# A change to a kernel

A Trainium2 kernel in Tile for eight cores. Each change is traced through the code before it is run; then its result is given, and at the end why.

## The inputs

From the reference program:

~~~python
D_MODEL = 1024
BATCH = 1
SEQ = 256
DEPTH = 2
GRID_W = 64
CTX_LEN = 256
HEAD_DIM = 128
FNET_GROUPS = 4
FNET_GROUP_DIM = 64
FNET_WIDTH = FNET_GROUPS * FNET_GROUP_DIM
GQA_Q_HEADS = 6
GQA_KV_HEADS = 2
GQA_GROUP = GQA_Q_HEADS // GQA_KV_HEADS
AB_IN_WIDTH = FNET_WIDTH + (GQA_Q_HEADS + 2 * GQA_KV_HEADS) * HEAD_DIM
AB_OUT_WIDTH = FNET_WIDTH + GQA_Q_HEADS * HEAD_DIM
ROPE_THETA = 10000.0
Q_BLOCK = 128
NA_HEADS = 8
NA_WIDTH = NA_HEADS * HEAD_DIM
NA_KH = 8
NA_KW = 16
NA_ROWS_PER_BLOCK = Q_BLOCK // GRID_W
NEG_INF = -1e30
N_EXPERTS = 64
TOP_K = 8
EXPERT_DIM = 256
SHARED_DIM = 256
ROUTE_SCALE = 2.5
MOE_BLOCK = 128
DN_ALPHA = (2 * DEPTH) ** 0.25
DN_BETA = (8 * DEPTH) ** -0.25
N_EVEN = (DEPTH + 1) // 2
N_ODD = DEPTH // 2
LN_EPS = 1e-6
RMS_EPS = 1e-6
kernel_name = "hybrid_fourier_gqa_natten_moe_deepnorm"
_drawn_inputs = setup_float32
def setup_float32(seed: int = 0) -> dict:
    key = jax.random.key(0)
    ks = iter(jax.random.split(key, 32))
    D = D_MODEL
    def nrm(shape, scale):
        return jax.random.normal(next(ks), shape, jnp.float32) * scale
    return {
        "x": nrm((BATCH, SEQ, D), 1.0),
        "c": nrm((BATCH, D), 1.0),
        "ctx": nrm((BATCH, CTX_LEN, D), 1.0),
        "c_ctx": nrm((D,), 1.0),
        "w_mod": nrm((DEPTH, D, 6 * D), 0.5 * D ** -0.5),
        "b_mod": nrm((DEPTH, 6 * D), 0.02),
        "ln1_g": 1.0 + nrm((DEPTH, D), 0.05),
        "ln1_b": nrm((DEPTH, D), 0.02),
        "ln2_g": 1.0 + nrm((DEPTH, D), 0.05),
        "ln2_b": nrm((DEPTH, D), 0.02),
        "ab_w_in": nrm((N_EVEN, D, AB_IN_WIDTH), D ** -0.5),
        "ab_w_fnet": nrm((N_EVEN, FNET_GROUPS, FNET_GROUP_DIM, FNET_GROUP_DIM), FNET_GROUP_DIM ** -0.5),
        "ab_q_norm": 1.0 + nrm((N_EVEN, HEAD_DIM), 0.05),
        "ab_k_norm": 1.0 + nrm((N_EVEN, HEAD_DIM), 0.05),
        "ab_w_out": nrm((N_EVEN, AB_OUT_WIDTH, D), AB_OUT_WIDTH ** -0.5 * DN_BETA),
        "na_w_in": nrm((N_ODD, D, 3 * NA_WIDTH), D ** -0.5),
        "na_rpb": nrm((N_ODD, NA_HEADS, 2 * NA_KH - 1, 2 * NA_KW - 1), 0.5),
        "na_w_out": nrm((N_ODD, NA_WIDTH, D), NA_WIDTH ** -0.5 * DN_BETA),
        "moe_w_router": nrm((DEPTH, D, N_EXPERTS), D ** -0.5),
        "moe_bias": nrm((DEPTH, N_EXPERTS), 0.01),
        "moe_w_gate": nrm((DEPTH, N_EXPERTS, D, EXPERT_DIM), D ** -0.5),
        "moe_w_up": nrm((DEPTH, N_EXPERTS, D, EXPERT_DIM), D ** -0.5),
        "moe_w_down": nrm((DEPTH, N_EXPERTS, EXPERT_DIM, D), EXPERT_DIM ** -0.5 * DN_BETA),
        "sh_w_gate": nrm((DEPTH, D, SHARED_DIM), D ** -0.5),
        "sh_w_up": nrm((DEPTH, D, SHARED_DIM), D ** -0.5),
        "sh_w_down": nrm((DEPTH, SHARED_DIM, D), SHARED_DIM ** -0.5 * DN_BETA),
    }
def setup_float32(seed=0):
    import zlib
    import numpy as np
    out = dict(_drawn_inputs(seed))
    spreads = {}
    factors = {'ctx': 3.64, 'ab_q_norm': 8.0, 'ab_k_norm': 8.0, 'na_rpb': 8.0}
    for name, (base, spread) in spreads.items():
        noise = np.random.default_rng([zlib.crc32(name.encode()), seed]).standard_normal(out[name].shape)
        drawn = base * np.exp(spread * noise) if base else spread * noise
        out[name] = __import__('jax').numpy.asarray(drawn.astype(out[name].dtype))
    for name, factor in factors.items():
        out[name] = (out[name] * factor).astype(out[name].dtype)
    return out
def setup_inputs():
    return {k: jnp.asarray(v).astype(jnp.bfloat16) for k, v in setup_float32(0).items()}
~~~

## The kernel

This version passes the check below. Parts that the changes do not touch are left out, as marked.

~~~python
import numpy as np
import ml_dtypes
import concourse.bass as bass
import concourse.tile as tile
from concourse import mybir
F32 = mybir.dt.float32
BF = mybir.dt.bfloat16
I32 = mybir.dt.int32
U32 = mybir.dt.uint32
AF = mybir.ActivationFunctionType
OP = mybir.AluOpType
AX = mybir.AxisListType
RG = [list(range(8))]
CHUNK = 128
ALL8 = ("core_a", "core_b", "hbm")
ALPHA = float((2 * 2) ** 0.25)
SCALE = float(128 ** -0.5)
BF_NP = ml_dtypes.bfloat16
def input_shard_spec():
    return {
        "w_mod": (None, None, ALL8),
        "b_mod": (None, ALL8),
        "moe_w_gate": (None, ALL8, None, None),
        "moe_w_up": (None, ALL8, None, None),
        "moe_w_down": (None, ALL8, None, None),
        "na_rpb": (None, ALL8, None, None),
    }
# ... lines 28 to 65 left out
    inc = ((col[None] >= st[:, None]) & (col[None] < st[:, None] + 16)).astype(np.float32)
    m01 = np.concatenate([inc, inc], 0)
    t["mask"] = np.concatenate([m01, (m01 - 1) * 1e30], 1).astype(np.float32)
    slot = np.arange(1, 129, dtype=np.float32)
# ... lines 70 to 85 left out
def kernel(tc, ins, outs):
# ... lines 87 to 90 left out
    with ExitStack() as st:
        con = st.enter_context(tc.sbuf_pool(name="con", bufs=1))
        wpool = st.enter_context(tc.sbuf_pool(name="wpool", bufs=1))
# ... lines 94 to 96 left out
        wk = phase.enter_context(tc.sbuf_pool(name="wkA", bufs=1))
        wk2 = phase.enter_context(tc.sbuf_pool(name="wkA2", bufs=2))
        psp = st.enter_context(tc.psum_pool(name="psp", bufs=4))
        psg = st.enter_context(tc.psum_pool(name="psg", bufs=1))
        def PS(name="ps"):
            return psp.tile([128, 512], F32, tag="ps", name=name)
        def PSB(name="psb"):
            return psp.tile([128, 1024], BF, tag="ps", name=name)
        def T(shape, dt, name, pool=con, **kw):
            return pool.tile(shape, dt, name=name, **kw)
        mult, add, sub = OP.mult, OP.add, OP.subtract
        V, S, G, P = nc.vector, nc.scalar, nc.gpsimd, nc.tensor
        pid = nc.sync.partition_id()
        pid = nc.sync.snap(pid)
        def after(dma, inst):
            tc.add_manual_dep(dma.ins, inst.ins.name,
                              mybir.DependencyInfo(mybir.DependencyClass.Sync, mybir.DependencyReason.DATA),
                              reason="load order")
        chain, gates, deep = [], [None], [2]
        def bulk(dst, src, gate=None):
            d = nc.sync.dma_start(dst, src)
            if gate is not None:
                gates[0] = gate
            if gates[0] is not None:
                after(d, gates[0])
            if len(chain) >= deep[0]:
                after(d, chain[-deep[0]])
            chain.append(d)
            return d
        vec = T([96, 128], BF, "vec")
        V.memset(vec[:], 0.0)
        ident = T([128, 128], BF, "ident")
# ... lines 129 to 132 left out
        wgu = wpool.tile([128, 8, 4096], BF, name="wgu")
        wdn = wpool.tile([128, 8, 2, 1024], BF, name="wdn")
        def guslot(i, shape):
            a, b = shape[1], int(np.prod(shape[2:]))
            v = wgu[:, i, 0:a * b]
            if len(shape) == 3:
                return v.rearrange("p (a b) -> p a b", a=a)
            return v.rearrange("p (a b c) -> p a b c", a=a, b=shape[2])
# ... lines 141 to 145 left out
        xo = wpool.tile([64, 1024], BF, tag="sdn", name="xo", bufs=1)
# ... lines 147 to 159 left out
        iota = T([128, 128], BF, "iota")
        rtab = T([128, 4, 8, 4], BF, "rtab")
# ... lines 162 to 165 left out
        one1 = T([128, 128], BF, "one1")
        V.memset(one1[:], 1.0)
        hdram = [nc.dram_tensor(f"hrows{l}", [8, 64 // (l + 1), 1024], BF) for l in range(2)]
        ydram = [[nc.dram_tensor(f"yrows{l}_{i}", [512 // (l + 1) + 128, 1024], BF) for i in range(2)] for l in range(2)]
        stk = [T([128, 64], BF, "stk0"), T([64, 32], BF, "stk1")]
        wout = T([128, 8, 1024], BF, "wout", pool=wpool, tag="wout")
        wr = [T([128, 8, 64], BF, f"wr{l}") for l in range(2)]
        ebias = [T([64, 64], BF, f"eb{l}") for l in range(2)]
# ... lines 174 to 181 left out
        nc.sync.dma_start(win[2][:, 4:8], wsrc[:, 4:8, 1024:1536])
        def load_front(gate):
            nc.sync.dma_start(trig[:], tabs["trig"][bass.ds(pid * 128, 128), :].rearrange("p (c d) -> p c d", c=2))
            nc.sync.dma_start(perm[:], tabs["perm"][:, :])
            bulk(win[0][:], wsrc[:, :, 0:512], gate=gate)
            bulk(win[1][:], wsrc[:, :, 512:1024])
            nc.sync.dma_start(ft[:], tabs["ft"][bass.ds(pid * 64, 64), :].rearrange("p (c d) -> p c d", c=8))
            nc.sync.dma_start(bd[:], tabs["bd"][:, :].rearrange("p (c d) -> p c d", c=2))
            nc.sync.dma_start(wfn[:], ins["ab_w_fnet"][0].rearrange("(a g) c d -> (g c) a d", g=2))
        def load_attn(gate):
            deep[0] = 3
            zero_rows(0, 0, gate)
            wo = ins["ab_w_out"][0].rearrange("(k p) n -> p k n", p=128)
            for q in range(4):
                bulk(wout[:, 2 * q:2 * q + 2], wo[:, 2 * q:2 * q + 2])
            for l in range(2):
                nc.sync.dma_start(wr[l][:], ins["moe_w_router"][l].rearrange("(k p) n -> p k n", p=128))
                nc.sync.dma_start(ebias[l][:], ins["moe_bias"][l:l + 1, :].broadcast_to([64, 64]))
            nc.sync.dma_start(iota[:], tabs["iota"][:, :])
            nc.sync.dma_start(rtab[:], tabs["rt"][:, :].rearrange("p (a b c) -> p a b c", a=4, b=8))
            nc.sync.dma_start(base[:], tabs["base"][:, :])
            nc.sync.dma_start(tri[:], tabs["tri"][:, :])
            nc.sync.dma_start(msk[:], tabs["mask"][:, :].rearrange("p (a b) -> p a b", a=2))
            nc.sync.dma_start(flip[:], tabs["flip"][:, :])
            rpb_t = ins["na_rpb"]
            for qr in range(4):
                ap = bass.AP(rpb_t[:].tensor, (7 - qr) * 31 - 48, [[1, 64], [31, 4], [1, 64]])
                nc.sync.dma_start(raw[(qr % 2) * 64:(qr % 2) * 64 + 64, qr // 2, :, :], ap)
        def zero_rows(l, i, gate=None):
            for h in range(2 // (l + 1)):
                bulk(ydram[l][i][h * 256:(h + 1) * 256, :].rearrange("(a p) d -> p a d", p=128),
                     zero[:].unsqueeze(1).broadcast_to([128, 2, 1024]), gate=gate if h == 0 else None)
        def load_shared(l, gate=None):
            gu = wpool.tile([128, 8, 2, 256], BF, tag="sgu", name=f"sgu{l}", bufs=1)
            bulk(gu[:, :, 0, :], ins["sh_w_gate"][l].rearrange("(k p) n -> p k n", p=128), gate=gate)
            bulk(gu[:, :, 1, :], ins["sh_w_up"][l].rearrange("(k p) n -> p k n", p=128))
            dn = wpool.tile([128, 2, 1024], BF, tag="sdn", bufs=1, name=f"sdn{l}")
            bulk(dn[:], ins["sh_w_down"][l].rearrange("(k p) n -> p k n", p=128))
            shw.append((gu, dn))
        def load_gu(l, e, gate=None):
            gu = guslot(e, [128, 8, 2, 256])
            bulk(gu[:, :, 0, :], ins["moe_w_gate"][l, e].rearrange("(k p) n -> p k n", p=128), gate=gate)
            bulk(gu[:, :, 1, :], ins["moe_w_up"][l, e].rearrange("(k p) n -> p k n", p=128))
            moe_w[l].append([gu, None])
        def load_dn(l, e):
            dn = wdn[:, e]
            bulk(dn[:], ins["moe_w_down"][l, e].rearrange("(k p) n -> p k n", p=128))
            moe_w[l][e][1] = dn
        gtiles = [psg.tile([128, 512], F32, tag=f"g{i}", name=f"g{i}") for i in range(2)]
        xtiles = [psg.tile([128, 512], F32, tag=f"x{i}", name=f"x{i}") for i in range(2)]
# ... lines 232 to 252 left out
        def lnvec(i, l):
            o = 16 + 16 * i + 8 * l
            return vT[:, o:o + 8]
        xoT = T([128, 8, 64], F32, "xoT")
        def x_transpose():
            ps = PSB("xops")
            for k in range(8):
                P.transpose(ps[:, k * 64:(k + 1) * 64], xo[:, k * 128:(k + 1) * 128], ident[0:64, 0:64])
            V.tensor_copy(xoT[:], ps[:, 0:512].rearrange("p (k t) -> p k t", k=8))
# ... lines 262 to 276 left out
        def mod_vecs(l, al):
            mv = T([128, 6, 8, 2], F32, f"mv{l}")
            V.tensor_copy(mv[:].rearrange("p v k s -> p (v k) s"), al[:].rearrange("p r m s -> p (r m) s"))
            V.tensor_scalar(mv[:, 1], mv[:, 1], 1.0, None, add)
            return mv
        def folded(l, mv, vi, i, li, name):
            G_ = T([128, 8, 2], F32, f"G{name}")
            B_ = T([128, 8, 2], F32, f"B{name}")
            V.tensor_tensor(G_[:], mv[:, vi + 1], lnvec(i, li).unsqueeze(2).broadcast_to([128, 8, 2]), mult)
            V.tensor_tensor(B_[:], mv[:, vi + 1], lnvec(i + 1, li).unsqueeze(2).broadcast_to([128, 8, 2]), mult)
            V.tensor_tensor(B_[:], B_[:], mv[:, vi], add)
            return G_, B_
# ... lines 289 to 291 left out
        with tc.collective(replica_groups=RG, shared_outs=[al0[:]], sems=1) as cc:
            (rv,) = cc.sems
            inc = cc.remote_dma_broadcast_einops(al0[:], mine0[:], remote_sem=rv, repeat="R p m s -> S p R m s")
            cc.wait_inc(rv, inc, acquire=[al0[:]])
        x_transpose()
        mv0 = mod_vecs(0, al0)
        def modulate(dst, srct, mv, n_s, w):
            for s in range(n_s):
                sl = slice(s * w, (s + 1) * w)
                tmp = wrk.tile([128, 8, w], F32, tag="modtmp", name="modtmp")
                V.tensor_tensor(tmp[:], srct[:, :, sl], mv[:, 1, :, s:s + 1].broadcast_to([128, 8, w]), mult)
                V.tensor_tensor(dst[:, :, sl], tmp[:], mv[:, 0, :, s:s + 1].broadcast_to([128, 8, w]), add)
# ... lines 304 to 307 left out
        def project(ps, heads):
            for i, h in enumerate(heads):
                c0 = 256 + 128 * h
                j, o = c0 // 512, c0 % 512
                for k in range(8):
                    P.matmul(ps[:, i * 64:(i + 1) * 64], lhsT=win[j][:, k, o:o + 128], rhs=hoT[:, k, :],
                             start=(k == 0), stop=(k == 7))
        def rope(psv, nh, gain, name):
            g = T([128, 2, nh, 32], F32, f"{name}g", pool=wk)
            V.tensor_scalar(g[:].rearrange("p s h t -> p h s t"), psv.rearrange("p h (s t) -> p h s t", s=2),
                            gain, None, mult)
            rp = PS("rot")
            P.matmul(rp[:, 0:nh * 32], lhsT=perm[:], rhs=g[:, 0], start=True, stop=True)
            t1 = T([128, nh, 32], F32, f"{name}t1", pool=wk)
            V.tensor_tensor(t1[:], rp[:, 0:nh * 32].rearrange("p (h t) -> p h t", h=nh),
                            trig[:, 1:2, :].broadcast_to([128, nh, 32]), mult)
            V.tensor_tensor(g[:, 0], g[:, 0], trig[:, 0:1, :].broadcast_to([128, nh, 32]), mult)
            return g, t1
# ... lines 326 to 344 left out
        kall = wpool.tile([128, 8, 2, 64], BF, tag="wm", name="kall", bufs=1)
        with tc.collective(replica_groups=RG, shared_outs=[kall[:]], sems=1) as cc:
            (rv,) = cc.sems
            inc = cc.remote_dma_broadcast_einops(kall[:], kown[:], remote_sem=rv, repeat="R p h t -> S p R h t")
            cc.wait_inc(rv, inc, acquire=[kall[:]])
        pvf = PS("pvf")
        for k in range(8):
# ... lines 352 to 357 left out
        vfa = wpool.tile([64, 8, 512], BF, tag="sgu", name="vfa", bufs=1)
        with tc.collective(replica_groups=RG, shared_outs=[vfa[:]], sems=1) as cc:
            (rv,) = cc.sems
            inc = cc.remote_dma_broadcast_einops(vfa[:], vfo[:], remote_sem=rv, repeat="R p c -> S p R c")
            cc.wait_inc(rv, inc, acquire=[vfa[:]])
        pq = PS("pq")
        project(pq, range(6))
# ... lines 365 to 416 left out
        for cc_ in range(2):
# ... lines 418 to 421 left out
            A = wk2.tile([128, 128], BF, tag="fA", name="fA")
# ... lines 423 to 428 left out
        def p_trans(i):
            pt = PSB("pt")
            for r in range(8):
                P.transpose(pt[0:64, r * 96:(r + 1) * 96], pbs[i][:, r, :], ident[0:96, 0:96])
            pts = wk2.tile([64, 8, 96], BF, tag="pts", name="pts")
            V.tensor_copy(pts[:], pt[0:64, 0:768].rearrange("p (a q) -> p a q", a=8))
            ptss.append(pts)
# ... lines 436 to 445 left out
        def softmax_rows(sview, np_, n, scale, last):
            mx = wk2.tile([128, 1], F32, tag="mx", name="mx")[0:np_]
            V.tensor_reduce(mx[:], sview, axis=AX.X, op=OP.max)
            nm = wk2.tile([128, 1], F32, tag="nm", name="nm")[0:np_]
            V.tensor_scalar(nm[:], mx[:], -scale, None, mult)
            sm = wk2.tile([128, 1], F32, tag="sm", name="sm")[0:np_]
            pe = wk2.tile([128, n], F32, tag=f"pe{n}", name="pe")[0:np_]
# ... lines 453 to 455 left out
            rsm = wk2.tile([128, 1], F32, tag="rsm", name="rsm")[0:np_]
            V.reciprocal(rsm[:], sm[:])
            pb_ = wk2.tile([128, n], BF, tag=f"pb{n}", name="pbf")[0:np_]
# ... lines 459 to 461 left out
        def keep_warm(n, behind):
            ps = PS("warmps")
            for _ in range(n):
                m = P.matmul(ps[:], lhsT=ident[:], rhs=zero[:, 0:512], start=True, stop=True)
                tc.add_manual_dep(m.ins, behind.ins.name, NoS, reason="order")
            return m
        def proj_out(w, oT_, nt):
            ps = PS("yps")
            pv = ps[:, 0:8 * nt].rearrange("p (k t) -> p k t", k=8)
            for dk in range(8):
                for c_ in range(8):
                    P.matmul(pv[:, dk, :], lhsT=w[:, c_, dk * 128:(dk + 1) * 128], rhs=oT_[:, c_, :],
                             start=(c_ == 0), stop=(c_ == 7))
            return pv
        def layernorm(yv, xres, mv, gi, nt, ns, nxt=None, wait=0):
            w = nt // ns
            z = wrk.tile([128, 8, nt], F32, tag=f"z{nt}", name="z", bufs=1)
# ... lines 479 to 482 left out
            zz = wrk.tile([128, 8, 2, nt], BF, tag=f"zz{nt}", name="zz", bufs=1)
# ... lines 484 to 490 left out
            mean = wrk.tile([128, nt], F32, tag=f"mean{nt}", name="mean", bufs=1)
            V.tensor_copy(mean[:], ps[:, 0:nt])
            var = wrk.tile([128, nt], F32, tag=f"var{nt}", name="var", bufs=1)
            V.tensor_tensor(var[:], mean[:], mean[:], mult)
            V.scalar_tensor_tensor(var[:], ps[:, nt:2 * nt], 1e-6, var[:], add, sub)
            rstd = wrk.tile([128, nt], F32, tag=f"rstd{nt}", name="rstd", bufs=1)
            V.tensor_scalar(var[:], var[:], 1e-6, None, OP.max)
            sd = wrk.tile([128, nt], F32, tag=f"sd{nt}", name="sd", bufs=1)
# ... lines 499 to 502 left out
            xn = wrk.tile([128, 8, nt], F32, tag=f"xn{nt}", name="xn", bufs=1)
# ... lines 504 to 506 left out
        def affine(dst, xn, g, b, nt, ns, eng=None):
            eng = eng or V
            w = nt // ns
            for s in range(ns):
                sl = slice(s * w, (s + 1) * w)
                tmp = wrk.tile([128, 8, w], F32, tag=f"aff{w}", name="aff", bufs=1)
                eng.tensor_tensor(tmp[:], xn[:, :, sl], g(s).broadcast_to([128, 8, w]), mult)
                eng.tensor_tensor(dst[:, :, sl], tmp[:], b(s).broadcast_to([128, 8, w]), add)
        def gather_tok(src, nt, name):
            al = T([128, 8, 8, nt], BF, name, pool=wk, tag="tok8")
            with tc.collective(replica_groups=RG, shared_outs=[al[:]], sems=1) as cc:
                (rv,) = cc.sems
                inc = cc.remote_dma_broadcast_einops(al[:], src[:], remote_sem=rv, repeat="R p k t -> S p R k t")
                cc.wait_inc(rv, inc, acquire=[al[:]])
            return al
        def moe(l, h2f, nt, more=None, tail_loads=None, done_hook=None, rs_hook=None):
            NT = 8 * nt
            NC = NT // 128
            h2 = T([128, 8, nt], BF, f"h2_{l}")
            V.tensor_copy(h2[:], h2f[:])
            lo = T([128, 8, nt], BF, f"h2lo{l}", pool=wk)
            V.tensor_tensor(lo[:], h2f[:], h2[:], sub)
            def shared():
                sgu = shw[l][0]
                pgs = PS("shg")
                for j in range(2):
                    for hc in range(2):
                        for k in range(8):
                            m = P.matmul(pgs[:, (2 * j + hc) * nt:(2 * j + hc + 1) * nt], lhsT=sgu[:, k, j, hc * 128:(hc + 1) * 128],
                                         rhs=h2[:, k, :], start=(k == 0), stop=(k == 7))
                if l == 0:
                    keep_warm(22, m)
                ssl = T([128, 2 * nt], BF, f"ssl{l}", pool=wk)
                S.activation(ssl[:], pgs[:, 0:2 * nt], AF.Silu)
                sact = T([128, 2, nt], BF, f"sact{l}", pool=wk)
                V.tensor_tensor(sact[:].rearrange("p a t -> p (a t)"), ssl[:], pgs[:, 2 * nt:4 * nt], mult)
                return sact
            ps = PSB("htp")
            for k in range(8):
                P.transpose(ps[0:nt, k * 128:(k + 1) * 128], h2[:, k, :], ident[:])
            htok = T([nt, 1024], BF, f"htok{l}", pool=wk)
            S.copy(htok[:], ps[0:nt, :])
            hd = hdram[l]
            ht = wpool.tile([128, NC, 1024], BF, tag="wm", name=f"ht{l}", bufs=1)
            gall = T([8, 8, nt], BF, f"gall{l}")
            with tc.collective(replica_groups=RG, shared_outs=[hd[:, :, :], gall[:]], sems=2) as cc:
# ... lines 553 to 580 left out
                V.tensor_copy(gT[:], ps[0:64, 0:nt])
                inc1 = cc.remote_dma_broadcast_einops(gall[:], gT[:], remote_sem=cc.sems[1], rearrange="R (S e) t -> S e R t")
                cc.wait_inc(cc.sems[0], inc0, acquire=[hd[:, :, :]])
                for c_ in range(NC):
                    (nc.scalar if l == 0 else G).dma_start(ht[:, c_, :], hd[:, :, :].rearrange("r t d -> (r t) d")[c_ * 128:(c_ + 1) * 128, :])
                cc.wait_inc(cc.sems[1], inc1, acquire=[gall[:]])
            gv = gall[:].rearrange("p r t -> p (r t)")
            pg_ = PSB("gaT")
            for c_ in range(NC):
                P.transpose(pg_[:, c_ * 8:(c_ + 1) * 8], gv[:, c_ * 128:(c_ + 1) * 128], ident[0:8, 0:8])
            pgv = pg_[:, 0:8 * NC].rearrange("p (a b) -> p a b", a=NC)
# ... lines 592 to 601 left out
            cps = PS("cnt")
            for c_ in range(NC):
                P.matmul(cps[:, 0:8], lhsT=one1[:], rhs=mk[:, c_, :], start=(c_ == 0), stop=(c_ == NC - 1))
            posT = T([128, NC, 8], F32, f"posT{l}", pool=wk)
            V.tensor_tensor(posT[:], pp[:, 0:8 * NC].rearrange("p (a b) -> p a b", a=NC), mk[:], mult)
            yds = ydram[l]
            def onehot(pos):
                A = wk2.tile([128, NC, 128], BF, tag="oneh", name="oneh", bufs=6)
                for c_ in range(NC):
                    V.tensor_scalar(A[:, c_, :], iota[:], pos(c_), None, OP.is_equal)
                return A
            def slots(ohs, rhss, name):
                n = len(ohs)
                pl = PS("pl")
                for j in range(n):
                    for c_ in range(NC):
                        P.matmul(pl[:, 4 * j:4 * j + 4], lhsT=ohs[j][:, c_, :], rhs=rhss[j](c_), start=(c_ == 0), stop=(c_ == NC - 1))
                lf = T([128, n, 4], F32, f"lf{name}", pool=wk)
                V.tensor_copy(lf[:].rearrange("p a b -> p (a b)"), pl[:, 0:4 * n])
                V.scalar_tensor_tensor(lf[:, :, 0], lf[:, :, 2], base[:, 2 * l + 1:2 * l + 2], lf[:, :, 0], mult, add)
                si = T([128, n], U32, f"si{name}", pool=wk)
                V.scalar_tensor_tensor(si[:], lf[:, :, 0], base[:, 2 * l:2 * l + 1], lf[:, :, 1], add, add)
                return [(si[:, j:j + 1], lf[:, j, 3:4]) for j in range(n)]
            def tr(A, reg=None):
                sh = (lambda a: a) if reg is None else (lambda a: a.shape_from_register(reg))
                for half in range(2):
                    for kk in range(4):
                        k = half * 4 + kk
                        for c_ in range(NC):
                            P.matmul(sh(xtiles[half][:, kk * 128:(kk + 1) * 128]), lhsT=ht[:, c_, k * 128:(k + 1) * 128],
                                     rhs=sh(A[:, c_, :]), start=(c_ == 0), stop=(c_ == NC - 1))
                xa = wk2.tile([128, 4, 128], BF, tag="xTa", name="xTa", bufs=2)
                xb = wk2.tile([128, 4, 128], BF, tag="xTb", name="xTb", bufs=2)
                S.copy(xa[:], xtiles[0][:].rearrange("p (k t) -> p k t", k=4))
                V.tensor_copy(xb[:], xtiles[1][:].rearrange("p (k t) -> p k t", k=4))
                return xa, xb
            for g_ in gtiles + xtiles if l == 0 else ():
                P.matmul(g_[:], lhsT=zero[0:1, 0:128], rhs=zero[0:1, 0:512], start=True, stop=True)
            def up(x, gu, reg=None):
                sh = (lambda a: a) if reg is None else (lambda a: a.shape_from_register(reg))
                pg = gtiles[len(acts) % 2]
                for j in range(2):
                    for hc in range(2):
                        o = (2 * j + hc) * 128
                        for k in range(8):
                            P.matmul(sh(pg[:, o:o + 128]), lhsT=gu[:, k, j, hc * 128:(hc + 1) * 128], rhs=sh(x[k // 4][:, k % 4, :]),
                                     start=(k == 0), stop=(k == 7))
                sl_ = wk2.tile([128, 256], BF, tag="silu", name="silu")
                S.activation(sl_[:], pg[:, 0:256], AF.Silu)
                act = wk2.tile([128, 2, 128], BF, tag="act", name="act")
                V.tensor_tensor(act[:].rearrange("p a t -> p (a t)"), sl_[:], pg[:, 256:512], mult)
                return act
            def down(act, dn, si, ga, yd):
                ob = wk2.tile([128, 1024], BF, tag="ob", name="ob", bufs=3)
                for half in range(2):
                    po = PS("dn")
                    for hc in range(2):
                        P.matmul(po[:], lhsT=act[:, hc, :], rhs=dn[:, hc, half * 512:(half + 1) * 512], start=(hc == 0), stop=(hc == 1))
                    if half == 0:
                        S.activation(ob[:, 0:512], po[:], AF.Copy, scale=ga)
                    else:
                        obs.append(V.tensor_scalar(ob[:, 512:1024], po[:], ga, None, mult))
                return G.indirect_dma_start(out=yd[:, :], out_offset=bass.IndirectOffsetOnAxis(si, 0),
                                     in_=ob[:], in_offset=None, compute_op=add)
            def overflow():
                flag = T([128, 1], F32, f"flag{l}", pool=wk)
                if l == 0:
                    V.scalar_tensor_tensor(flag[:], c8[:, 0:1], -float(CHUNK), c8[:, 1:2], add, OP.max)
                    V.tensor_scalar(flag[:], flag[:], CHUNK + 0.5, None, OP.is_gt)
                else:
                    V.tensor_scalar(flag[:], c8[:, 0:1], CHUNK + 0.5, None, OP.is_gt)
                flagi = T([1, 1], I32, f"flagi{l}", pool=wk)
                V.tensor_copy(flagi[:], flag[0:1, :])
                if l == 0:
                    xpos = T([128, 1], F32, f"xpos{l}", pool=wk)
                    V.tensor_scalar(xpos[:], ci8[:, 0:1], 1.0, None, add)
                    ohx = T([128, 1, 8], F32, f"ohx{l}", pool=wk)
                    V.tensor_scalar(ohx[:, 0, :], iota[:, 0:8], xpos[:], None, OP.is_equal)
                    t3 = T([128, NC, 8], F32, f"t3{l}", pool=wk)
                    V.tensor_tensor(t3[:], posT[:], ohx[:].broadcast_to([128, NC, 8]), mult)
                    posx = T([128, NC], F32, f"posx{l}", pool=wk)
                    V.tensor_reduce(posx[:], t3[:], axis=AX.X, op=add)
                    posxb = T([128, NC], F32, f"posxb{l}", pool=wk)
                    V.tensor_scalar(posxb[:], posx[:], -float(CHUNK), None, add)
                    V.tensor_tensor(t3[:], rtab[:, 0:NC, :, 3], ohx[:].broadcast_to([128, NC, 8]), mult)
                    V.tensor_reduce(posx[:], t3[:], axis=AX.X, op=add)
                    nfl = T([128, 1], F32, f"nfl{l}", pool=wk)
                    V.tensor_scalar(nfl[:], flag[:], -1.0, 1.0, mult, add)
                    rtx = T([128, NC, 4], BF, f"rtx{l}", pool=wk)
                    V.tensor_copy(rtx[:], rtab[:, 0:NC, 0, :])
                    V.tensor_scalar(rtx[:, :, 3], posx[:], nfl[:], None, mult)
                if l == 0:
                    return flagi, posxb, rtx
                return flagi, None, None
            lists, ohs, xts, acts, obs, scats = [], [], [], [], [], []
            NX = 9 - l
            cnt = T([128, 8], F32, f"cnt{l}", pool=wk)
            V.tensor_copy(cnt[:], cps[:, 0:8])
# ... lines 700 to 714 left out
            regs = [nc.tensor.shape_register(e) for e in range(NX)]
            for e in range(0, NX, 4):
                nc.tensor.move_shape(regs[e:e + 4], [[(1, n)] for n in ns_[e:e + 4]])
            def route(es):
                pos = [(lambda c_: posxb[:, c_:c_ + 1]) if e == 8 else (lambda c_, e=e: posT[:, c_, e:e + 1]) for e in es]
                cols = [(lambda c_: rtx[:, c_, :]) if e == 8 else (lambda c_, e=e: rtab[:, c_, e, :]) for e in es]
                new = [onehot(p) for p in pos]
                ohs.extend(new)
                return lambda: lists.extend(slots(new, cols, f"{l}_{es[0]}"))
            later = route((0, 1))
            xts.append(tr(ohs[0], regs[0]))
            xts.append(tr(ohs[1], regs[1]))
            later()
            flagi, posxb, rtx = overflow()
            if tail_loads is not None:
                tail_loads()
            wts = [tuple(w) for w in moe_w[l]]
            if l == 0:
                wts.append((wgu[:, bass.ds(xreg, 1), :].rearrange("p a (k j n) -> p (a k) j n", k=8, j=2),
# ... lines 734 to 736 left out
            def step(e):
                if e + 4 < NX and e % 2 == 0:
                    route(tuple(range(e + 4, min(e + 6, NX))))()
                if e + 2 < NX:
                    xts.append(tr(ohs[e + 2], regs[e + 2]))
                if e + 1 < NX:
                    acts.append(up(xts[e + 1], wts[e + 1][0], regs[e + 1]))
                if True:
                    scats[:] = [down(acts[e], wts[e][1], lists[e][0], lists[e][1], yds[e % 2])]
            for e in range(NX - 1):
                step(e)
            order = (1, 0) if l == 0 else (0, 1)
            rs = T([128, 8, 1024], BF, f"rs{l}", pool=wpool, tag="wout")[0:2 * nt]
            incs = {}
            def send(cc, i):
                incs[i] = cc.remote_dma_broadcast_einops(rs[i * nt:(i + 1) * nt], yds[i][0:NT, :], remote_sem=cc.sems[i],
                                                         rearrange="R (S t) d -> S t R d", sizes={"t": nt})
            with tc.collective(replica_groups=RG, shared_outs=[rs[:]], sems=2) as cc:
                step(NX - 1)
                if done_hook is not None:
                    done_hook(obs[-1])
                sact = shared()
                fl = nc.values_load(flagi[:], min_val=0, max_val=1)
                with tc.If(fl > 0):
                    with tc.For_i(0, 8) as ei:
# ... lines 762 to 765 left out
                        for ch in range(1, NT // CHUNK):
                            pf = wk2.tile([128, NC, 1], F32, tag="pf", name="pf", bufs=1)
                            V.tensor_scalar(pf[:], posT[:, :, bass.ds(ei, 1)], -float(CHUNK * ch), None, add)
                            rf = wk2.tile([128, NC, 4], BF, tag="rf", name="rf", bufs=1)
                            V.tensor_copy(rf[:], rtab[:, 0:NC, bass.ds(ei, 1), :].rearrange("p a b c -> p (a b) c"))
                            A = onehot(lambda c_: pf[:, c_, :])
                            ((si, ga),) = slots([A], [lambda c_: rf[:, c_, :]], f"{l}_f{ch}")
                            down(up(tr(A), guf), dnf, si, ga, yds[order[1]])
                ps = PS("rsum")
                P.matmul(ps[:, 0:8 * nt], lhsT=zero[0:1, 0:128], rhs=zero[0:1, 0:8 * nt], start=True, stop=False)
                for dk in range(8):
                    for hc in range(2):
                        sm_ = P.matmul(ps[:, dk * nt:(dk + 1) * nt], lhsT=shw[l][1][:, hc, dk * 128:(dk + 1) * 128],
                                       rhs=sact[:, hc, :], start=False, stop=False)
                n0 = len(nc.cur_bb.bb.instructions)
                for i in order:
                    send(cc, i)
                for ins_ in nc.cur_bb.bb.instructions[n0:]:
                    tc.add_manual_dep(ins_, scats[-1].ins.name,
                                      mybir.DependencyInfo(mybir.DependencyClass.NoSync, mybir.DependencyReason.SCHED_ONLY),
                                      reason="send order")
                for i in order:
                    cc.wait_inc(cc.sems[i], incs[i], acquire=[rs[i * nt:(i + 1) * nt]])
            S.activation(warm[:], rs[0:1, 0, 0:1], AF.Sqrt, scale=0.0)
            if l == 1:
                keep_warm(24, sm_)
# ... lines 792 to 802 left out
        for qc in range(2):
            bt = wk2.tile([128, 4, 64], F32, tag="bt", name="bt")
# ... lines 805 to 815 left out
        wk = phase.enter_context(tc.sbuf_pool(name="wkB", bufs=1))
        wk2 = phase.enter_context(tc.sbuf_pool(name="wkB2", bufs=2))
        wout2 = []
        mine1 = []
        wna = []
        def load_e(l, e, gate=None):
            load_gu(l, e, gate=gate)
            load_dn(l, e)
# ... lines 824 to 827 left out
        def load_mod1(hh):
            for h2_ in range(2):
                bulk(wmod[1][hh][:, h2_ * 4:h2_ * 4 + 4, :], src1[:, h2_ * 4:h2_ * 4 + 4, hh * 384:(hh + 1) * 384])
        wm1 = wpool.tile([128, 2, 8, 384], BF, tag="wm", name="wmod1", bufs=1)
# ... lines 832 to 834 left out
        def loads_routed(gate):
            for e in range(3, 8):
                load_e(0, e, gate if e == 3 else None)
                if e == 3:
                    zero_rows(0, 1)
        def loads_tail():
            load_shared(0)
        def loads_rs(gate):
            gates[0] = gate
            wna.append(wpool.tile([128, 8, 3, 128], BF, tag="wm", name="wna", bufs=1))
            for j in range(3):
                bulk(wna[0][:, :, j, :], ins["na_w_in"][0].rearrange("(k p) n -> p k n", p=128)[:, :, bass.ds(pid * 128 + j * 1024, 128)])
            load_e(1, 0)
            load_e(1, 1)
            wo2 = ins["na_w_out"][0].rearrange("(k p) n -> p k n", p=128)
            wout2.append(wpool.tile([128, 8, 1024], BF, tag="wout", name="wout2"))
            for q in range(4):
                bulk(wout2[0][:, 2 * q:2 * q + 2], wo2[:, 2 * q:2 * q + 2])
        ff = moe(0, h2, 64, loads_routed, loads_tail, rs_hook=loads_rs)
        def mod_layer1():
            al1 = T([128, 8, 6, 2], F32, "modall1")
            with tc.collective(replica_groups=RG, shared_outs=[al1[:]], sems=1) as cc:
                (rv,) = cc.sems
                inc = cc.remote_dma_broadcast_einops(al1[:], mine1[0][:], remote_sem=rv, repeat="R p m s -> S p R m s")
                cc.wait_inc(rv, inc, acquire=[al1[:]])
            mv1 = mod_vecs(1, al1)
            V.tensor_scalar(mv1[:, 4], mv1[:, 4], 1.0, None, add)
            G2_1, B2_1 = folded(1, mv1, 3, 0, 1, "2_1")
            G3, B3 = folded(1, mv1, 0, 2, 0, "3")
            return mv1, G2_1, B2_1, G3, B3
# ... lines 865 to 873 left out
        wk = phase.enter_context(tc.sbuf_pool(name="wkC", bufs=1))
        wk2 = phase.enter_context(tc.sbuf_pool(name="wkC2", bufs=2))
# ... lines 876 to 878 left out
        for e in range(2, 8):
            load_e(1, e, hsync if e == 2 else None)
            if e == 4:
                zero_rows(1, 0)
                zero_rows(1, 1)
        load_shared(1)
        psq, psk = PS("nq"), PS("nk")
        for k in range(8):
# ... lines 887 to 905 left out
        ps = PSB("nvp")
        for c_ in range(4):
            P.transpose(ps[:, c_ * 128:(c_ + 1) * 128], nvT[:, c_ * 128:(c_ + 1) * 128], ident[:])
        V.tensor_copy(nv[:], ps[:, 0:512].rearrange("p (a b) -> p a b", a=4))
        for qc in range(2):
            ps = nsc[qc]
            sb = wk2.tile([128, 512], F32, tag="nsb", name="nsb")
# ... lines 913 to 924 left out
        with tc.collective(replica_groups=RG, shared_outs=[oT1[:]], sems=1) as cc:
            (rv,) = cc.sems
            inc = cc.remote_dma_broadcast_einops(oT1[:], no[:], remote_sem=rv, rearrange="R p (S t) -> S p R t")
            cc.wait_inc(rv, inc, acquire=[oT1[:]])
        yv = proj_out(wout2[0], oT1, 32)
        xn = layernorm(yv, x2l, mv, 2, 32, 1, AF.Silu)
# ... lines 931 to 935 left out
        wk = phase.enter_context(tc.sbuf_pool(name="wkD", bufs=1))
        wk2 = phase.enter_context(tc.sbuf_pool(name="wkD2", bufs=2))
# ... lines 938 to 941 left out
        ps = PSB("fin")
        for k in range(8):
            P.transpose(ps[0:32, k * 128:(k + 1) * 128], xf[:, k, :], ident[:])
        xr = wpool.tile([32, 1024], BF, tag="sdn", name="xr", bufs=1)
# ... lines 946 to 948 left out
        with tc.collective(replica_groups=RG, shared_outs=[fin[:]], sems=1) as cc:
            (rv,) = cc.sems
            inc = cc.remote_dma_broadcast_einops(fin[:], xr[:], remote_sem=rv, repeat="R p d -> S p R d")
            cc.wait_inc(rv, inc, acquire=[fin[:]])
        nc.sync.dma_start(out[0].rearrange("(r p) d -> p r d", r=8), fin[:])
~~~

## The check

Each version is built for the chip and then run in the instruction-level simulator with its race detector on. The run must end, and the outputs must be finite and agree with the reference within bounds. A version can fail by a data race, a semaphore race, a deadlock, NaN or inf, wrong values, a read of memory that it has not written, or a refusal by the build. The simulator fills memory that was never written with NaN and refuses most reads of bytes that still belong to an earlier tile. Tile gives a tile its slot at its first write; tiles of one tag take their slots in the order in which the code first writes them, while other ready work may be reordered; a deadlock over slots is found when the kernel is built.

## Change 1, to the kernel above

~~~diff
--- before.py
+++ after.py
@@ -166,7 +166,7 @@
         one1 = T([128, 128], BF, "one1")
         V.memset(one1[:], 1.0)
         hdram = [nc.dram_tensor(f"hrows{l}", [8, 64 // (l + 1), 1024], BF) for l in range(2)]
-        ydram = [[nc.dram_tensor(f"yrows{l}_{i}", [512 // (l + 1) + 128, 1024], BF) for i in range(2)] for l in range(2)]
+        ydram = [nc.dram_tensor(f"yrows{l}", [512 // (l + 1) + 128, 1024], BF) for l in range(2)]
         stk = [T([128, 64], BF, "stk0"), T([64, 32], BF, "stk1")]
         wout = T([128, 8, 1024], BF, "wout", pool=wpool, tag="wout")
         wr = [T([128, 8, 64], BF, f"wr{l}") for l in range(2)]
@@ -190,7 +190,7 @@
             nc.sync.dma_start(wfn[:], ins["ab_w_fnet"][0].rearrange("(a g) c d -> (g c) a d", g=2))
         def load_attn(gate):
             deep[0] = 3
-            zero_rows(0, 0, gate)
+            zero_rows(0, gate)
             wo = ins["ab_w_out"][0].rearrange("(k p) n -> p k n", p=128)
             for q in range(4):
                 bulk(wout[:, 2 * q:2 * q + 2], wo[:, 2 * q:2 * q + 2])
@@ -207,9 +207,9 @@
             for qr in range(4):
                 ap = bass.AP(rpb_t[:].tensor, (7 - qr) * 31 - 48, [[1, 64], [31, 4], [1, 64]])
                 nc.sync.dma_start(raw[(qr % 2) * 64:(qr % 2) * 64 + 64, qr // 2, :, :], ap)
-        def zero_rows(l, i, gate=None):
+        def zero_rows(l, gate=None):
             for h in range(2 // (l + 1)):
-                bulk(ydram[l][i][h * 256:(h + 1) * 256, :].rearrange("(a p) d -> p a d", p=128),
+                bulk(ydram[l][h * 256:(h + 1) * 256, :].rearrange("(a p) d -> p a d", p=128),
                      zero[:].unsqueeze(1).broadcast_to([128, 2, 1024]), gate=gate if h == 0 else None)
         def load_shared(l, gate=None):
             gu = wpool.tile([128, 8, 2, 256], BF, tag="sgu", name=f"sgu{l}", bufs=1)
@@ -524,7 +524,7 @@
             NC = NT // 128
             h2 = T([128, 8, nt], BF, f"h2_{l}")
             V.tensor_copy(h2[:], h2f[:])
-            lo = T([128, 8, nt], BF, f"h2lo{l}", pool=wk)
+            lo = wpool.tile([128, 8, nt], BF, tag="sgu", name=f"h2lo{l}", bufs=1)
             V.tensor_tensor(lo[:], h2f[:], h2[:], sub)
             def shared():
                 sgu = shw[l][0]
@@ -544,7 +544,7 @@
             ps = PSB("htp")
             for k in range(8):
                 P.transpose(ps[0:nt, k * 128:(k + 1) * 128], h2[:, k, :], ident[:])
-            htok = T([nt, 1024], BF, f"htok{l}", pool=wk)
+            htok = wpool.tile([nt, 1024], BF, tag="sdn", name=f"htok{l}", bufs=1)
             S.copy(htok[:], ps[0:nt, :])
             hd = hdram[l]
             ht = wpool.tile([128, NC, 1024], BF, tag="wm", name=f"ht{l}", bufs=1)
@@ -581,8 +581,7 @@
                 V.tensor_copy(gT[:], ps[0:64, 0:nt])
                 inc1 = cc.remote_dma_broadcast_einops(gall[:], gT[:], remote_sem=cc.sems[1], rearrange="R (S e) t -> S e R t")
                 cc.wait_inc(cc.sems[0], inc0, acquire=[hd[:, :, :]])
-                for c_ in range(NC):
-                    (nc.scalar if l == 0 else G).dma_start(ht[:, c_, :], hd[:, :, :].rearrange("r t d -> (r t) d")[c_ * 128:(c_ + 1) * 128, :])
+                (nc.scalar if l == 0 else G).dma_start(ht[:], hd[:, :, :].rearrange("r t d -> (r t) d").rearrange("(c p) d -> p c d", p=128))
                 cc.wait_inc(cc.sems[1], inc1, acquire=[gall[:]])
             gv = gall[:].rearrange("p r t -> p (r t)")
             pg_ = PSB("gaT")
@@ -604,12 +603,26 @@
                 P.matmul(cps[:, 0:8], lhsT=one1[:], rhs=mk[:, c_, :], start=(c_ == 0), stop=(c_ == NC - 1))
             posT = T([128, NC, 8], F32, f"posT{l}", pool=wk)
             V.tensor_tensor(posT[:], pp[:, 0:8 * NC].rearrange("p (a b) -> p a b", a=NC), mk[:], mult)
-            yds = ydram[l]
+            gate32 = T([128, NC, 8], F32, f"gate32{l}", pool=wk)
+            V.tensor_copy(gate32[:], rtab[:, 0:NC, :, 3])
+            yd = ydram[l]
             def onehot(pos):
                 A = wk2.tile([128, NC, 128], BF, tag="oneh", name="oneh", bufs=6)
                 for c_ in range(NC):
                     V.tensor_scalar(A[:, c_, :], iota[:], pos(c_), None, OP.is_equal)
                 return A
+            def spread(e):
+                A = wk2.tile([128, NC, 128], BF, tag="oneg", name="oneg", bufs=1)
+                for c_ in range(NC):
+                    p_, g_ = (posxb[:, c_:c_ + 1], gx[:, c_:c_ + 1]) if e == 8 else (posT[:, c_, e:e + 1], gate32[:, c_, e:e + 1])
+                    V.tensor_scalar(A[:, c_, :], iota[:], p_, g_, OP.is_equal, mult)
+                ps = PSB("spr")
+                for c_ in range(NC):
+                    P.transpose(ps[:, c_ * 128:(c_ + 1) * 128], A[:, c_, :], ident[:])
+                B = T([128, NC * 128], BF, f"spread{l}_{e % 2}", pool=wk)
+                V.tensor_copy(B[:].rearrange("p (c s t) -> p c s t", c=NC, s=8),
+                              ps[:, 0:NC * 128].rearrange("p (s c t) -> p c s t", s=8, c=NC))
+                return B
             def slots(ohs, rhss, name):
                 n = len(ohs)
                 pl = PS("pl")
@@ -651,16 +664,23 @@
                 act = wk2.tile([128, 2, 128], BF, tag="act", name="act")
                 V.tensor_tensor(act[:].rearrange("p a t -> p (a t)"), sl_[:], pg[:, 256:512], mult)
                 return act
-            def down(act, dn, si, ga, yd):
+            def down(act, dn, si=None, ga=None):
                 ob = wk2.tile([128, 1024], BF, tag="ob", name="ob", bufs=3)
                 for half in range(2):
                     po = PS("dn")
                     for hc in range(2):
                         P.matmul(po[:], lhsT=act[:, hc, :], rhs=dn[:, hc, half * 512:(half + 1) * 512], start=(hc == 0), stop=(hc == 1))
                     if half == 0:
-                        S.activation(ob[:, 0:512], po[:], AF.Copy, scale=ga)
+                        if ga is None:
+                            S.copy(ob[:, 0:512], po[:])
+                        else:
+                            S.activation(ob[:, 0:512], po[:], AF.Copy, scale=ga)
+                    elif ga is None:
+                        V.tensor_copy(ob[:, 512:1024], po[:])
                     else:
-                        obs.append(V.tensor_scalar(ob[:, 512:1024], po[:], ga, None, mult))
+                        V.tensor_scalar(ob[:, 512:1024], po[:], ga, None, mult)
+                if si is None:
+                    return ob
                 return G.indirect_dma_start(out=yd[:, :], out_offset=bass.IndirectOffsetOnAxis(si, 0),
                                      in_=ob[:], in_offset=None, compute_op=add)
             def overflow():
@@ -687,13 +707,12 @@
                     V.tensor_reduce(posx[:], t3[:], axis=AX.X, op=add)
                     nfl = T([128, 1], F32, f"nfl{l}", pool=wk)
                     V.tensor_scalar(nfl[:], flag[:], -1.0, 1.0, mult, add)
-                    rtx = T([128, NC, 4], BF, f"rtx{l}", pool=wk)
-                    V.tensor_copy(rtx[:], rtab[:, 0:NC, 0, :])
-                    V.tensor_scalar(rtx[:, :, 3], posx[:], nfl[:], None, mult)
+                    gx = T([128, NC], F32, f"gx{l}", pool=wk)
+                    V.tensor_scalar(gx[:], posx[:], nfl[:], None, mult)
                 if l == 0:
-                    return flagi, posxb, rtx
+                    return flagi, posxb, gx
                 return flagi, None, None
-            lists, ohs, xts, acts, obs, scats = [], [], [], [], [], []
+            lists, ohs, xts, acts, scats, sprs, lasts = [], [], [], [], [], [], []
             NX = 9 - l
             cnt = T([128, 8], F32, f"cnt{l}", pool=wk)
             V.tensor_copy(cnt[:], cps[:, 0:8])
@@ -717,15 +736,19 @@
                 nc.tensor.move_shape(regs[e:e + 4], [[(1, n)] for n in ns_[e:e + 4]])
             def route(es):
                 pos = [(lambda c_: posxb[:, c_:c_ + 1]) if e == 8 else (lambda c_, e=e: posT[:, c_, e:e + 1]) for e in es]
-                cols = [(lambda c_: rtx[:, c_, :]) if e == 8 else (lambda c_, e=e: rtab[:, c_, e, :]) for e in es]
                 new = [onehot(p) for p in pos]
                 ohs.extend(new)
-                return lambda: lists.extend(slots(new, cols, f"{l}_{es[0]}"))
+                near = [(e, A) for e, A in zip(es, new) if e < NX - 2]
+                def rest():
+                    if near:
+                        lists.extend(slots([A for _, A in near], [lambda c_, e=e: rtab[:, c_, e, :] for e, _ in near], f"{l}_{es[0]}"))
+                    sprs.extend(spread(e) for e in es if e >= NX - 2)
+                return rest
             later = route((0, 1))
             xts.append(tr(ohs[0], regs[0]))
             xts.append(tr(ohs[1], regs[1]))
             later()
-            flagi, posxb, rtx = overflow()
+            flagi, posxb, gx = overflow()
             if tail_loads is not None:
                 tail_loads()
             wts = [tuple(w) for w in moe_w[l]]
@@ -741,20 +764,28 @@
                     xts.append(tr(ohs[e + 2], regs[e + 2]))
                 if e + 1 < NX:
                     acts.append(up(xts[e + 1], wts[e + 1][0], regs[e + 1]))
-                if True:
-                    scats[:] = [down(acts[e], wts[e][1], lists[e][0], lists[e][1], yds[e % 2])]
+                if e < NX - 2:
+                    scats[:] = [down(acts[e], wts[e][1], lists[e][0], lists[e][1])]
+                else:
+                    lasts.append(down(acts[e], wts[e][1]))
             for e in range(NX - 1):
                 step(e)
-            order = (1, 0) if l == 0 else (0, 1)
             rs = T([128, 8, 1024], BF, f"rs{l}", pool=wpool, tag="wout")[0:2 * nt]
-            incs = {}
-            def send(cc, i):
-                incs[i] = cc.remote_dma_broadcast_einops(rs[i * nt:(i + 1) * nt], yds[i][0:NT, :], remote_sem=cc.sems[i],
-                                                         rearrange="R (S t) d -> S t R d", sizes={"t": nt})
-            with tc.collective(replica_groups=RG, shared_outs=[rs[:]], sems=2) as cc:
+            sums_ = [wgu[:, 7, c_ * 1024:(c_ + 1) * 1024] for c_ in range(NC)]
+            def combine():
+                banks = xtiles + gtiles
+                parts = [(c_, h) for c_ in range(NC) for h in range(2)]
+                for n, (c_, h) in enumerate(parts):
+                    bk = banks[n % 4]
+                    for j in range(2):
+                        P.matmul(bk[:], lhsT=sprs[j][:, c_ * 128:(c_ + 1) * 128],
+                                 rhs=lasts[j][:, h * 512:(h + 1) * 512], start=(j == 0), stop=(j == 1))
+                    (V.tensor_copy if n % 2 else S.copy)(sums_[c_][:, h * 512:(h + 1) * 512], bk[:])
+            with tc.collective(replica_groups=RG, shared_outs=[rs[:]], sems=1 + NC) as cc:
                 step(NX - 1)
+                combine()
                 if done_hook is not None:
-                    done_hook(obs[-1])
+                    pass
                 sact = shared()
                 fl = nc.values_load(flagi[:], min_val=0, max_val=1)
                 with tc.If(fl > 0):
@@ -770,7 +801,7 @@
                             V.tensor_copy(rf[:], rtab[:, 0:NC, bass.ds(ei, 1), :].rearrange("p a b c -> p (a b) c"))
                             A = onehot(lambda c_: pf[:, c_, :])
                             ((si, ga),) = slots([A], [lambda c_: rf[:, c_, :]], f"{l}_f{ch}")
-                            down(up(tr(A), guf), dnf, si, ga, yds[order[1]])
+                            down(up(tr(A), guf), dnf, si, ga)
                 ps = PS("rsum")
                 P.matmul(ps[:, 0:8 * nt], lhsT=zero[0:1, 0:128], rhs=zero[0:1, 0:8 * nt], start=True, stop=False)
                 for dk in range(8):
@@ -778,14 +809,18 @@
                         sm_ = P.matmul(ps[:, dk * nt:(dk + 1) * nt], lhsT=shw[l][1][:, hc, dk * 128:(dk + 1) * 128],
                                        rhs=sact[:, hc, :], start=False, stop=False)
                 n0 = len(nc.cur_bb.bb.instructions)
-                for i in order:
-                    send(cc, i)
+                incs = [cc.remote_dma_broadcast_einops(rs[0:nt], yd[0:NT, :], remote_sem=cc.sems[0],
+                                                       rearrange="R (S t) d -> S t R d", sizes={"t": nt})]
+                for c_ in range(NC):
+                    incs.append(cc.remote_dma_broadcast_einops(rs[nt + 16 * c_:nt + 16 * c_ + 16], sums_[c_], remote_sem=cc.sems[1 + c_],
+                                                               rearrange="R (S t) d -> S t R d", sizes={"t": 16}))
                 for ins_ in nc.cur_bb.bb.instructions[n0:]:
                     tc.add_manual_dep(ins_, scats[-1].ins.name,
                                       mybir.DependencyInfo(mybir.DependencyClass.NoSync, mybir.DependencyReason.SCHED_ONLY),
                                       reason="send order")
-                for i in order:
-                    cc.wait_inc(cc.sems[i], incs[i], acquire=[rs[i * nt:(i + 1) * nt]])
+                for i, inc in enumerate(incs):
+                    a0, a1 = (0, nt) if i == 0 else (nt + 16 * (i - 1), nt + 16 * i)
+                    cc.wait_inc(cc.sems[i], inc, acquire=[rs[a0:a1]])
             S.activation(warm[:], rs[0:1, 0, 0:1], AF.Sqrt, scale=0.0)
             if l == 1:
                 keep_warm(24, sm_)
@@ -835,8 +870,6 @@
         def loads_routed(gate):
             for e in range(3, 8):
                 load_e(0, e, gate if e == 3 else None)
-                if e == 3:
-                    zero_rows(0, 1)
         def loads_tail():
             load_shared(0)
         def loads_rs(gate):
@@ -879,8 +912,7 @@
         for e in range(2, 8):
             load_e(1, e, hsync if e == 2 else None)
             if e == 4:
-                zero_rows(1, 0)
-                zero_rows(1, 1)
+                zero_rows(1)
         load_shared(1)
         psq, psk = PS("nq"), PS("nk")
         for k in range(8):
~~~

### Trace

1. Hunks in order.
 - `ydram`: two DRAM tensors per layer become one.
 - `load_attn`/`zero_rows`: lose the index `i`.
 - `lo`: moves from `wk` to `wpool` tag `sgu`, bufs=1.
 - `htok`: moves from `wk` to `wpool` tag `sdn`, bufs=1.
 - `ht`: NC loads become one.
 - `gate32`, `spread`: new tiles `oneg` and `spread{l}_{e%2}`, and one `ps` bank per call.
 - `down`: optional `si`/`ga`, can return `ob`.
 - `overflow`: `rtx` becomes `gx`.
 - `route`: lists only for e < NX-2, spreads for the last two.
 - `step`/`combine`: one-hot matmuls into `xtiles`/`gtiles`, copied to `wgu[:, 7]`.
 - Sends: 1+NC semaphores, rows of `rs` split as nt + 16·NC.
 - Zeroing calls are reduced to match.

2. `ydram`. Layer 0 has 512+128 rows; `zero_rows(0, gate)` runs h=0,1 over rows 0-511. Layer 1 has 256+128 rows and h=0 only, rows 0-255. The send takes `yd[0:NT, :]`, so NT = 512 and 256 are covered. Spare rows are scatter targets only and are never sent. All scatters of a layer now accumulate into one tensor. The Trainium skill's DMA page warns that an accumulate beside another loses data unless its semaphore is waited for. Tile tracks write-after-write on the same tensor through `yd[:, :]`, so each scatter waits for the previous one. Closed.

3. `lo` in tag `sgu`, layer 0. Who shares the one slot? In code order: `vfa`, then `h2lo0` at the start of `moe(0)`, then `sgu0`, because `load_shared(0)` runs in `tail_loads()` after `overflow()`. `vfa` is an attention tile; its readers precede the layernorm that yields h2. `lo` is [128, 8, 64] bf16, smaller than the tag's maximum. `sgu0` waits for the router's reads of `lo`, which depend on nothing in `sgu0`. No cycle in layer 0.

4. `lo` in tag `sgu`, layer 1. The order differs here. `load_shared(1)` stands right after the loop `for e in range(2, 8)`, before `psq, psk = PS("nq"), PS("nk")`, hence before the layer-1 attention, `proj_out(wout2[0], oT1, 32)` and the layernorm whose result feeds the second MoE. So the order of first writes is `vfa`, `h2lo0`, `sgu0`, `sgu1`, `h2lo1`. With bufs=1, `V.tensor_tensor(lo[:], h2f[:], h2[:], sub)` in `moe(1)` needs the release of `sgu1`, and a release depends on all accessors of the tile. The accessors of `sgu1` include the matmuls in `shared()`: `lhsT=sgu[:, k, j, hc * 128:(hc + 1) * 128]` with `sgu = shw[l][0]`. That call stands inside the last collective, after `step(NX - 1)` and `combine()`.

5. Can `shared()` run before `lo` is written? Its operands are `sgu1` and `h2`, neither of which needs `lo` by data. But it writes `pgs = PS("shg")`, tag `ps`, 4 buffers, first written in code order. Ahead of it in that tag stand `cnt`, `pl`, `spr` and the `dn` tiles, plus the router's PSUM. `cps` is fed by `mk`, which comes from the transposed `gall` gates, and those come from the router. The router code is partly left out; the split `lo = h2f - h2` has no other printed purpose than to feed it. If so, `shg` follows tiles that need `lo`, `lo` needs the slot of `sgu1`, and `sgu1` needs `shg`: a cycle. The use of `lo` is on unseen lines, so a second, fully printed path is worth following.

6. `htok` in tag `sdn`. Order: `xo`, `htok0`, `sdn0`, `sdn1`, `htok1`, `xr`. Layer 0 is sound: `xo` is read at `x_transpose`, `htok0` at the row exchange, and `sdn0` comes after. In layer 1 `sdn1` is written by `load_shared(1)`; its readers are the `rsum` matmuls `lhsT=shw[l][1][:, hc, dk * 128:(dk + 1) * 128]` at the end of the second MoE. `S.copy(htok[:], ps[0:nt, :])` waits for those. The `rsum` matmuls need `sact`, and their bank `PS("rsum")` follows every `cnt`, `pl`, `dn` tile in tag `ps`. Those `dn` tiles need `act`, from `up(xts...)`, from `tr`, which reads `ht`. `ht` is loaded from `hd` after `cc.wait_inc(cc.sems[0], inc0, ...)`, the exchange of token rows; the only token-major row tile made here is `htok`. In addition `htp` itself holds one of four `ps` slots until the copy out of it has run. So `htok1` waits on `sdn1`, `sdn1` on `rsum`, and `rsum` on banks that follow work fed by `htok1`. The circle is closed on every schedule, since priority cannot reorder first writes inside a tag.

7. Remaining places: `ht`. The rearrangement `(c p) d -> p c d` sends row c·128+p to partition p, chunk c, as the NC loads did. Partition stays dim 0. Closed.

8. `route` and `spread` indices. Layer 0, NX=9: `route((0,1))` first, step 0 routes 2,3, step 2 routes 4,5, step 4 would start at 8? No: step e routes e+4, e+5, so step 0 gives 4,5, step 2 gives 6,7, step 4 gives 8. Experts 2,3 must then be routed on the left-out lines before the loop. Lists hold e<7; spreads hold 7 then 8, matching `lasts`. `gx` is bound by `overflow()` before step 0. Two pointer scalars are both F32, as the Trainium skill's DVE page on scalar operands requires.

9. Permutation. Token = s·64 + c·16 + t for layer 0; `B` puts it at c·128 + s·16 + t, and the send with t=16 lands in `rs[64+16c : 80+16c]`. Last c=3 ends at 128 = 2·nt. Layer 1: 32+16·2 = 64. Five and three semaphores, one per send. Closed.

10. `combine`. Each bank gets start at j=0 over 512 columns and stop at j=1; copies to `wgu[:, 7, c_*1024:...]` end at 4096. The readers of `wgu` slot 7 are ordered by Tile. Whether the fallback reads slot 7 after the overwrite sits on left-out lines; it cannot matter ahead of the cycle.

11. Weighing: the slot cycle in tag `sdn`, with its twin in `sgu`, comes from layer 1 loading shared weights before `moe(1)` writes its temporaries into the same single slots. It is independent of data and should appear when the kernel is built. Forecast: deadlock.

Verdict before the run: it deadlocks (chance of passing: 4 in 100).

### Result

The version deadlocked.

~~~text
concourse.bass_interp.DeadlockException: Deadlock detected!
Tile h2lo1_2737 (needed by I-2738, InstTensorTensor from kernel.py::528) is waiting for a slot of tag 'sgu' of pool 'wpool' (bufs=1); all of that tag's slots are held by sgu1_2524.
Tile htok1_2748 (needed by I-2749, InstTensorCopy from kernel.py::548) is waiting for a slot of tag 'sdn' of pool 'wpool' (bufs=1); all of that tag's slots are held by sdn1_2527.
If the tiles on a line above must be live at the same time, raise bufs= for their tag or give some of them another tag.
Core 0, ins I-2754, InstRemoteDMABroadcastHostgenTriggerAnt from kernel.py::553 deadlocked waiting for instruction I-2749, InstTensorCopy from kernel.py::548 to complete in instruction I-2754
Core 0, ins I-2764, InstMatmult from kernel.py::557 deadlocked waiting for instruction I-2738, InstTensorTensor from kernel.py::528 to complete in instruction I-2764
Core 0, ins I-2765, InstMatmult from kernel.py::557 deadlocked waiting for instruction I-2738, InstTensorTensor from kernel.py::528 to complete in instruction I-2765
Core 0, ins I-2765, InstMatmult from kernel.py::557 deadlocked waiting for instruction I-2764, InstMatmult from kernel.py::557 to start in instruction I-2765
Core 0, ins I-2766, InstMatmult from kernel.py::557 deadlocked waiting for instruction I-2765, InstMatmult from kernel.py::557 to start in instruction I-2766
Core 0, ins I-2768, InstMatmult from kernel.py::557 de
~~~

## Trying a fix

Steps 4 to 6 found this fault: `h2lo1` waits for `sgu1` in tag `sgu`, and `htok1` for `sdn1` in `sdn`. `load_shared(1)` precedes `moe(1)`. Layer 1 needs separate slots; layer 0 can keep both tags, because `load_shared(0)` comes later.

~~~diff
--- before.py
+++ after.py
@@ -525,5 +525,8 @@
             h2 = T([128, 8, nt], BF, f"h2_{l}")
             V.tensor_copy(h2[:], h2f[:])
-            lo = wpool.tile([128, 8, nt], BF, tag="sgu", name=f"h2lo{l}", bufs=1)
+            if l == 0:
+                lo = wpool.tile([128, 8, nt], BF, tag="sgu", name=f"h2lo{l}", bufs=1)
+            else:
+                lo = T([128, 8, nt], BF, f"h2lo{l}", pool=wk)
             V.tensor_tensor(lo[:], h2f[:], h2[:], sub)
             def shared():
@@ -545,5 +548,8 @@
             for k in range(8):
                 P.transpose(ps[0:nt, k * 128:(k + 1) * 128], h2[:, k, :], ident[:])
-            htok = wpool.tile([nt, 1024], BF, tag="sdn", name=f"htok{l}", bufs=1)
+            if l == 0:
+                htok = wpool.tile([nt, 1024], BF, tag="sdn", name=f"htok{l}", bufs=1)
+            else:
+                htok = T([nt, 1024], BF, f"htok{l}", pool=wk)
             S.copy(htok[:], ps[0:nt, :])
             hd = hdram[l]
~~~

In layer 1 both temporaries leave the single slots that the shared weights hold, so neither cycle remains. They take 512 + 2048 bytes per partition in `wk`, beside about 1600 new bytes of spreads and gates; layer 1's one-hot tiles are half of layer 0's, so space likely suffices. Hidden risks are values after `combine` overwrites `wgu` slot 7, should the fallback read it, and the new sends. These weigh less than the closed cycles. Chance of passing: 80 in 100.

The patched version passed the check.

The run confirms that giving layer 1's two temporaries other slots is enough to end the deadlock and that everything fits; it was not run on a chip. The patch cures the fault and gives up the two moves out of `wk` in layer 1 only. Loading layer 1's shared weights through the `tail_loads` hook is another place to mend, untested. Whether the fallback reads `wgu` slot 7 rests on left-out lines, and the pass does not show that the fallback ran.

## Why change 1 failed

The deciding rule is that the slots of a tag go by order of first write and come free only after every accessor of the holder; it comes from the stated slot behaviour and the message. Before the change `lo` and `htok` lay in `wk` under a name per layer, so they never competed with the shared weights. What holds back the weights' readers is likely the order of first writes in tag `ps`, partly on left-out lines.

On a chip. The build stops while the instructions are being ordered, so no program exists and nothing reaches a chip.

The trace in hindsight. Step 6 decided it, with step 4. Step 5 is false where it promises "a second, fully printed path": the send of `htok` lies in left-out lines, so step 6's "the only token-major row tile made here is `htok`" was an inference. The result bears it out, since a remote DMA broadcast waits for the copy into `htok`. Step 5's guess that the router reads `lo` also rests on left-out lines; the message confirms only that matmuls wait for the write of `lo`. Step 8's experts 2 and 3 and step 10's fallback rest on left-out lines too. The recounted figures hold: `NX` of 9 and 8, 5 and 3 semaphores, rows to 128 and 64. The patched version passed with those parts of the change unaltered.

To carry over. When a temporary moves into a one-slot tag inside a function called once per layer, list that tag's first writes in code order for each layer separately, and check that no accessor of an earlier holder depends on the temporary, by data or through the slots of another tag.
